# A change to a kernel

A Trainium2 kernel in Tile for eight cores. Each change is traced through the code before it is run; then its result is given, and at the end why.

## The inputs

From the reference program:

~~~python
D_MODEL = 1024
BATCH = 1
SEQ = 256
DEPTH = 1
N_META = 16
LEAD = 128
N_PAD = LEAD - N_META
M_HEADS = 4
M_HEAD_DIM = D_MODEL // M_HEADS
M_INNER = M_HEADS * M_HEAD_DIM
CONV_W = 4
CHUNK = 64
F_BIAS_LO = 3.0
F_BIAS_HI = 6.0
A_HEADS = 8
A_HEAD_DIM = D_MODEL // (2 * A_HEADS)
A_VDIM = 2 * A_HEAD_DIM
A_INNER = A_HEADS * A_VDIM
Q_BLOCK = 128
N_EXPERTS = 16
N_GROUPS = 4
EXPERTS_PER_GROUP = N_EXPERTS // N_GROUPS
TOP_K = 2
D_EXPERT = D_MODEL
DN_ALPHA = (2 * DEPTH) ** 0.25
DN_BETA = (8 * DEPTH) ** -0.25
LN_EPS = 1e-5
NEG = -1e30
SPLITS = (M_INNER, M_INNER, M_HEADS, M_HEADS, A_INNER, A_INNER, A_INNER, D_MODEL, D_MODEL)
D_IN = 7176
kernel_name = 'hybrid_mlstm_diffattn_groupmoe_block'
~~~

The reference program's inputs, by name, type and shape, before any split over the cores:

~~~text
x: bfloat16 [1, 256, 1024]
meta_tokens: bfloat16 [16, 1024]
ln_in_g: bfloat16 [1024]
ln_in_b: bfloat16 [1024]
w_in: bfloat16 [1, 1024, 7176]
conv_w: bfloat16 [1, 4, 1024]
conv_b: bfloat16 [1, 1024]
wq_m: bfloat16 [1, 4, 256, 256]
wk_m: bfloat16 [1, 4, 256, 256]
wv_m: bfloat16 [1, 4, 256, 256]
b_i: bfloat16 [1, 4]
b_f: bfloat16 [1, 4]
m_norm_g: bfloat16 [1, 1024]
lam_q1: bfloat16 [1, 64]
lam_k1: bfloat16 [1, 64]
lam_q2: bfloat16 [1, 64]
lam_k2: bfloat16 [1, 64]
a_norm_g: bfloat16 [1, 128]
w_branch_m: bfloat16 [1, 1024, 1024]
w_branch_a: bfloat16 [1, 1024, 1024]
w_out: bfloat16 [1, 1024, 1024]
ln1_g: bfloat16 [1, 1024]
ln1_b: bfloat16 [1, 1024]
ln2_g: bfloat16 [1, 1024]
ln2_b: bfloat16 [1, 1024]
w_router: bfloat16 [1024, 16]
router_bias: bfloat16 [16]
w_gate_e: bfloat16 [1, 16, 1024, 1024]
w_up_e: bfloat16 [1, 16, 1024, 1024]
w_down_e: bfloat16 [1, 16, 1024, 1024]
~~~

## The kernel

This version passes the check below. Parts that the changes do not touch are left out, as marked.

~~~python
import concourse.bass as bass
from concourse import mybir
BF, H, F = mybir.dt.bfloat16, mybir.dt.float16, mybir.dt.float32
AF = mybir.ActivationFunctionType
OP = mybir.AluOpType
AX = mybir.AxisListType
CORES = ("core_a", "core_b", "hbm")
HEADS = ("core_a", "core_b")
G8 = [list(range(8))]
ALPHA = 2.0 ** 0.25
EPS = 1e-5
CAP = 64
LAM0 = 0.8 - 0.6
NEG = -1e30
DEPTH = 4
HOLD = {18: "ya", 19: "ym", 24: "part", 29: "h1", 33: "ws"}
def input_shard_spec():
    return {
        "conv_w": (None, None, HEADS),
        "conv_b": (None, HEADS),
        "wq_m": (None, HEADS, None, None),
        "wk_m": (None, HEADS, None, None),
# ... lines 23 to 33 left out
def kernel(tc, ins, outs):
    nc = tc.nc
    pid = nc.partition_id()
    V, S, T, P, Y = nc.vector, nc.scalar, nc.tensor, nc.gpsimd, nc.sync
    TOK = ((0, 0, 16), (1, 16, 128), (2, 144, 128))
    with tc.sbuf_pool(name="sb", bufs=1) as sb, tc.psum_pool(name="ps", bufs=8) as ps, tc.manual_schedule():
        def bank(name, dt=F):
            return ps.tile([128, 512] if dt == F else [128, 1024], dt, name=name, tag="bank")
        def tl(name, shape, dt=F, tag=None):
            return sb.tile([128, *shape], dt, name=name, tag=tag or name)
        def warm(n, width=128):
            wb = bank("wb")
            for _ in range(n):
                T.matmul(wb[:, :width], lhsT=ones16[:, :128], rhs=ones16[:, :width], start=True, stop=True)
        sync = mybir.DependencyInfo(mybir.DependencyClass.Sync, mybir.DependencyReason.DATA)
        def after(inst, dep):
            tc.add_manual_dep(inst.ins, dep.ins.name, sync, reason="load order")
        win = ins["w_in"][0]
        def wload(name, n, start):
            t = tl(name, [8, n], BF, tag=name)
            Y.dma_start(out=t[:], in_=win[:, bass.ds(start, n)].rearrange("(k p) n -> p k n", p=128))
            return t
        ones16 = tl("ones16", [272], H)
        V.memset(ones16[:], 1.0)
        prow = sb.tile([16, 128], BF, name="prow")
        prow2 = sb.tile([16, 128], BF, name="prow2")
        V.memset(prow2[:], 0.0)
        xt = tl("xt", [2, 1024], BF, tag="xt")
        x3 = ins["x"][0].rearrange("(t p) d -> p t d", p=128)
        for c in range(2):
            Y.dma_start(out=xt[:, 0, c * 512 : c * 512 + 512], in_=x3[:, 0, c * 512 : c * 512 + 512])
        Y.dma_start(out=xt[:, 1], in_=x3[:, 1])
        S.preload_act_table_set("natural_log_exp_and_others")
        xme = tl("xme", [128], BF)
        S.dma_start(out=xme[:], in_=ins["meta_tokens"].rearrange("i (k d) -> (i k) d", k=8))
        S.dma_start(out=prow[0:8], in_=ins["ln_in_g"][:].rearrange("(k p) -> k p", p=128))
        S.dma_start(out=prow[8:16], in_=ins["ln_in_b"][:].rearrange("(k p) -> k p", p=128))
        I32 = mybir.dt.int32
        iof, io8, io32 = tl("iof", [128], H), tl("io8", [128], H), tl("io32", [128], H)
        pin, pii, pcl = tl("pin", [1], I32), tl("pii", [2], I32), tl("pcl", [3])
        kw = dict(allow_small_or_imprecise_dtypes=True)
        P.iota(pin[:], [[0, 1]], base=0, channel_multiplier=1)
        P.iota(iof[:], [[1, 128]], base=0, channel_multiplier=0, **kw)
        P.iota(io8[:], [[1, 16], [0, 8]], base=0, channel_multiplier=0, **kw)
        P.iota(io32[:], [[0, 4], [1, 32]], base=0, channel_multiplier=0, **kw)
        io4 = sb.tile([4, 128], H, name="io4")
        P.iota(io4[:], [[1, 4], [0, 32]], base=0, channel_multiplier=0, **kw)
        V.tensor_scalar(pii[:, 0:1], pin[:], 3, None, OP.logical_shift_right)
        V.tensor_scalar(pii[:, 1:2], pin[:], 31, None, OP.bitwise_and)
        V.tensor_copy(out=pcl[:, 0:1], in_=pin[:])
        V.tensor_copy(out=pcl[:, 1:3], in_=pii[:])
        id16t, tri = tl("id16", [128], H), tl("tri", [272], H)
        id16 = id16t[:]
        V.tensor_scalar(id16, iof[:], pcl[:, 0:1], None, OP.is_equal)
        a48s = tl("a48s", [256])
        V.tensor_scalar(a48s[:, 128:256], io8[:], pcl[:, 1:2], 0.125, OP.is_equal, OP.mult)
        idb = tl("idb", [128], BF)
        V.tensor_copy(out=idb[:], in_=id16)
        m3 = tl("m3", [384], BF)
        maskt = tl("maskt", [128], BF)
        maskd = maskt[:]
        iota1 = tl("iota1", [CAP], H)
        sel4 = sb.tile([4, 128], BF, name="sel4")
        P.dma_start(out=prow2[0:8], in_=ins["conv_w"][0].rearrange("t (j p) -> (t j) p", p=128))
# ... lines 98 to 109 left out
        def hload(name):
            t = tl(name, [2, 256], BF)
            Y.dma_start(out=t[:], in_=ins[name][0, 0].rearrange("(i p) e -> p i e", p=128))
            return t
# ... lines 114 to 125 left out
        def chunk(out, in_):
            d = Y.dma_start(out=out, in_=in_)
            n = len(chunks)
            if n in HOLD:
                held[HOLD[n]] = d
            if len(chunks) >= DEPTH:
                after(d, chunks[-DEPTH])
            chunks.append(d)
# ... lines 134 to 137 left out
        for c0, n in ((0, 512), (512, 256), (768, 256)):
            ks = 1024 // n
            for k in range(0, 8, ks):
                for e in range(2):
                    chunk(
                        we["w_down_e"][e][:, k : k + ks, c0 : c0 + n],
                        ins["w_down_e"][0, e, k * 128 : (k + ks) * 128, c0 : c0 + n].rearrange(
                            "(k p) n -> p k n", p=128
                        ),
                    )
        epst = tl("epst", [1])
        V.memset(epst[:], EPS)
        epsr = sb.tile([1, 131], F, name="epsr")
        V.memset(epsr[:, 0:128], 1.0)
        V.memset(epsr[:, 128:129], 0.0)
        V.memset(epsr[:, 129:130], EPS)
        V.memset(epsr[:, 130:131], 0.0)
        mh = tl("mh", [4])
        V.memset(mh[:], -0.5)
        zer = tl("zer", [272])
        zt = tl("zt", [3, 2])
        V.memset(zt[:], 0.0)
        nb2 = tl("nb2", [3, 2])
        V.memset(nb2[:], 0.0)
        xm = tl("xm", [2, 275], H)
        V.memset(xm[:, :, 0:3], 0.0)
        vm = tl("vm", [3, 257], H)
        V.memset(vm[:, :, 256:257], 1.0)
        sel = tl("sel", [1024], BF)
        def prsqrt(out, var, n, scale=1.0):
            ve = tl(out.tensor.name + "_ve", [4])
            V.tensor_scalar(ve[:, :n], var, scale, EPS, OP.mult, OP.add)
            P.tensor_tensor(out, ve[:, :n], mh[:, :n], OP.pow)
        def arsqrt(out, var):
            S.activation(out, var, AF.Ln, bias=epst[:])
            S.activation(out, out, AF.Exp, scale=-0.5)
        bif = sb.tile([1, 2], BF, name="bif")
        cbrow = sb.tile([1, 256], BF, name="cbrow")
        ea = tl("ea", [8, 256], H, tag="ea")
        em = tl("em", [8, 256], H, tag="em")
        comb = tl("comb", [2, 16])
        xn = tl("xn", [2, 1024], H, tag="xn")
        xnm = tl("xnm", [128], H)
        st = tl("st", [2, 6])
        mv = tl("mv", [2])
        rs0 = tl("rs0", [1])
        warm(44)
        for c in range(2):
            V.bn_stats(st[:, c], xt[:, 0, c * 512 : c * 512 + 512])
        V.bn_aggr(mv[:], st[:].rearrange("p c s -> p (c s)"))
        prsqrt(rs0[:], mv[:, 1:2], 1)
        P.dma_start(out=bif[:, 0:1], in_=ins["b_i"][:, :])
        P.dma_start(out=bif[:, 1:2], in_=ins["b_f"][:, :])
        P.dma_start(out=cbrow[:], in_=ins["conv_b"][:, :])
        mgb, mgc = tl("mgb", [2], BF), tl("mgc", [2])
        P.dma_start(out=mgb[:], in_=ins["m_norm_g"][0].rearrange("(p j) -> p j", j=2))
        lamt = sb.tile([1, 4, 64], BF, name="lamt")
        for n, nm in enumerate(["lam_q1", "lam_k1", "lam_q2", "lam_k2"]):
            P.dma_start(out=lamt[:, n], in_=ins[nm][:, :])
        sx = tl("sx", [2])
        S.activation(xn[:, 1], xt[:, 1], AF.Identity, accum_out=sx[:, 0:1])
        S.activation(xn[:, 1], xt[:, 1], AF.Square, accum_out=sx[:, 1:2])
        ms6, ms2 = tl("ms6", [6]), tl("ms2", [2])
        V.bn_stats(ms6[:], xme[:])
        V.bn_aggr(ms2[:], ms6[:])
        V.scalar_tensor_tensor(ms2[:, 1:2], ms2[:, 0:1], ms2[:, 0:1], ms2[:, 1:2], OP.mult, OP.add)
        pps = bank("pps", H)
        ppsb = pps[:].bitcast(BF)
        T.transpose(ppsb[:, :16], prow[:], idb[:16, :16])
        mp = bank("mp")
        T.matmul(mp[:, :2], lhsT=a48s[:, 128:256], rhs=ms2[:], start=True, stop=True)
        pcol = tl("pcol", [32])
        V.tensor_scalar(xn[:, 0], xt[:, 0], mv[:, 0:1], rs0[:], OP.subtract, OP.mult)
        m1x, nv1, rs1, mrs = tl("m1x", [2]), tl("nv1", [1]), tl("rs1", [1]), tl("mrs", [1])
        V.tensor_scalar(m1x[:], sx[:], 1.0 / 1024, None, OP.mult)
        V.scalar_tensor_tensor(nv1[:], m1x[:, 0:1], m1x[:, 0:1], m1x[:, 1:2], OP.mult, OP.subtract)
        V.tensor_copy(out=pcol[:, 0:16], in_=ppsb[:, :16])
        mm2, mvv = tl("mm2", [2]), tl("mvv", [1])
        V.tensor_copy(out=mm2[:], in_=mp[:, :2])
        V.scalar_tensor_tensor(mvv[:], mm2[:, 0:1], mm2[:, 0:1], mm2[:, 1:2], OP.mult, OP.subtract)
        tps = [[bank(f"tp{k}", H) for k in range(4)], [bank(f"tq{k}", H) for k in range(2)]]
        hT = tl("hT", [8, 272], H)
        def hslot(k, t):
            n = 4 if t else 2
            return tps[t][k // n][:, (k % n) * 128 : (k % n) * 128 + 128]
        def evac(eng, k, t):
            dst = hT[:, k, 16 + t * 128 : 144 + t * 128]
            if eng is S:
                S.activation(dst, hslot(k, t), AF.Identity, bias=pcol[:, 8 + k : 9 + k], scale=pcol[:, k : k + 1])
            else:
                V.tensor_scalar(dst, hslot(k, t), pcol[:, k : k + 1], pcol[:, 8 + k : 9 + k], OP.mult, OP.add)
        for k in (0, 4, 1, 5, 2, 6, 3, 7):
            T.transpose(hslot(k, 0), xn[:, 0, k * 128 : k * 128 + 128], id16)
        warm(20)
        T.transpose(ppsb[:, 16:32], prow2[:], idb[:16, :16])
        S.activation(rs1[:], nv1[:], AF.Ln, bias=epst[:], scale=-1.0)
        S.activation(rs1[:], rs1[:], AF.Exp, scale=-0.5)
        S.activation(mrs[:], mvv[:], AF.Ln, bias=epst[:], scale=-1.0)
        S.activation(mrs[:], mrs[:], AF.Exp, scale=-0.5)
        evac(V, 0, 0)
        V.tensor_scalar(xn[:, 1], xt[:, 1], m1x[:, 0:1], rs1[:], OP.subtract, OP.mult)
        for k in (1, 2, 3):
            evac(V, k, 0)
        V.tensor_scalar(xnm[:], xme[:], mm2[:, 0:1], mrs[:], OP.subtract, OP.mult)
        for k in (4, 5, 6, 7):
            evac(S, k, 0)
        for k in (4, 5, 6, 7, 0, 1, 2, 3):
            T.transpose(hslot(k, 1), xn[:, 1, k * 128 : k * 128 + 128], id16)
        warm(6)
        mt = bank("mt", H)
        T.transpose(mt[:, :128], xnm[:], id16)
        warm(18)
        V.tensor_copy(out=pcol[:, 16:32], in_=ppsb[:, 16:32])
        for k in (0, 1, 2, 3):
            evac(V, k, 1)
        for k in (4, 5, 6, 7):
            evac(S, k, 1)
        mtv = mt[:, :128].rearrange("p (i k) -> p k i", k=8)
        hm = tl("hm", [8, 16])
        V.tensor_tensor(hm[:], mtv, pcol[:, 0:8].unsqueeze(2).to_broadcast([128, 8, 16]), OP.mult)
        V.tensor_tensor(hT[:, :, 0:16], hm[:], pcol[:, 8:16].unsqueeze(2).to_broadcast([128, 8, 16]), OP.add)
        V.memset(zer[:], 0.0)
        V.memset(sel[:], 0.0)
        V.tensor_scalar(tri[:, 0:128], iof[:], pcl[:, 0:1], None, OP.is_ge)
        V.memset(tri[:, 128:272], 1.0)
        V.tensor_scalar(maskd, iof[:], pcl[:, 0:1], NEG, OP.is_gt, OP.mult)
        V.memset(m3[:, 0:128], NEG)
        V.tensor_scalar(m3[:, 128:256], iof[:], pcl[:, 0:1], NEG, OP.is_lt, OP.mult)
        V.memset(m3[:, 256:384], 0.0)
        V.tensor_scalar(a48s[:, 0:128], io32[:], pcl[:, 2:3], 0.25, OP.is_equal, OP.mult)
        V.tensor_scalar(sel4[:], io4[:], pcl[:4, 0:1], None, OP.is_equal)
        V.tensor_scalar(iota1[:], iof[:, :CAP], 1.0, None, OP.add)
        cc1 = tc.collective(replica_groups=G8, shared_outs=[ea[:].rearrange("p k f -> p (k f)"), em[:]], sems=2)
        cc = cc1.__enter__()
        V.tensor_copy(
            out=wva[:, :, 128:130],
            in_=w8[:].rearrange("p k (g h) -> p k g h", g=2)[:, :, :, bass.ds(head, 1)].rearrange("p k g h -> p k (g h)"),
        )
        P.tensor_copy(out=mgc[:], in_=mgb[:])
        hTo = tl("hTo", [8, 128], H)
        P.tensor_copy(out=hTo[:], in_=hT[:, :, bass.ds(half * 128 + 16, 128)])
        wr = tl("wr", [8, 16], BF)
        P.dma_start(out=wr[:].rearrange("p (k j) n -> p k (j n)", j=2), in_=ins["w_router"][:, :].rearrange("(k p j) n -> p k (j n)", p=128, j=2))
        rb = sb.tile([32, 16], BF, name="rb")
        P.dma_start(out=rb[:], in_=ins["router_bias"][:].unsqueeze(0).to_broadcast([32, 16]))
        lnrow = sb.tile([4, 4, 256], BF, name="lnrow")
        for n, nm in enumerate(["ln1_g", "ln1_b", "ln2_g", "ln2_b"]):
            src = ins[nm]
            src = src[:] if len(src.shape) == 1 else src[0]
            P.dma_start(out=lnrow[:, n], in_=src.rearrange("(q f) -> q f", q=4))
        lnp = tl("lnp", [4, 256], BF, tag="wo")
        s4a = tl("s4a", [8, 256], H, tag="xt")
        tok = tl("tok", [2, 1024], H, tag="xn")
        xps = []
        for j in range(2):
            xp = bank("xp")
            for k in range(8):
                T.matmul(xp[:, :272], lhsT=wxm[:, k, j * 128 : j * 128 + 128], rhs=hT[:, k], start=k == 0, stop=k == 7)
            (V.tensor_copy if j else S.copy)(out=xm[:, j, 3:275], in_=xp[:, :272])
        va = tl("va", [3, 128], H)
        for t, o, n in TOK:
            vp = bank("vp")
            for k in range(8):
                T.matmul(vp[:n, :130], lhsT=hT[:, k, o : o + n], rhs=wva[:, k], start=k == 0, stop=k == 7, skip_group_check=True)
                if k == 0:
                    T.matmul(
                        vp[:n, 128:130], lhsT=ones16[0:1, :n], rhs=bif[:], start=False, stop=False, skip_group_check=True
                    )
            V.tensor_copy(out=zt[:n, t], in_=vp[:n, 128:130])
            if t == 2:
                zabs, zmin = tl("zabs", [3]), tl("zmin", [3])
                V.scalar_tensor_tensor(zabs[:], zt[:, :, 1], -1.0, zt[:, :, 1], OP.mult, OP.min)
                V.tensor_scalar(zmin[:], zt[:, :, 1], 0.0, None, OP.min)
                ez, lz = tl("ez", [3]), tl("lz", [3])
                S.activation(ez[:], zabs[:], AF.Exp)
                S.activation(lz[:], ez[:], AF.Ln, bias=1.0)
            S.copy(out=va[:n, t], in_=vp[:n, :128])
        gates = tl("gates", [2, 3])
        V.tensor_copy(out=gates[:, 0], in_=zt[:, :, 0])
        V.tensor_tensor(gates[:, 1], lz[:], zmin[:], OP.subtract)
        ghl = tl("ghl", [2, 2, 3], H)
        V.tensor_copy(out=ghl[:, 0], in_=gates[:])
        V.tensor_tensor(ghl[:, 1], gates[:], ghl[:, 0], OP.subtract)
        dw = tl("dw", [8, 128], BF)
        for n in range(8):
            V.tensor_scalar(dw[:, n], idb[:], pcol[:, 16 + n : 17 + n], None, OP.mult)
        S.preload_act_table_set("exp_and_others")
        kap = bank("kap")
        for k in range(8):
            T.matmul(kap[:, :272], lhsT=wka[:, k], rhs=hT[:, k], start=k == 0, stop=k == 7)
        qaT = tl("qaT", [256], H)
        kaT = tl("kaT", [272], H)
        V.tensor_copy(out=kaT[:], in_=kap[:, :272])
        gbc = bank("gbc")
        gcol = bank("gcol")
        first = True
        for t, o, n in TOK:
            for z in range(2):
                T.matmul(
                    gbc[:, o:272], lhsT=ghl[:n, z, 1, t : t + 1].to_broadcast([n, 128]), rhs=tri[:n, 0 : 272 - o],
                    start=first, stop=False, skip_group_check=True,
                )
                first = False
                T.matmul(
                    gbc[:, o : o + n], lhsT=ghl[:n, z, 0, t : t + 1].to_broadcast([n, 128]), rhs=id16[:n, :n],
                    start=False, stop=t == 2 and z == 1, skip_group_check=True,
                )
        for t, o, n in TOK:
            for t2, o2, n2 in TOK[: t + 1]:
                lt = tri[:n2, 0:n] if t2 == t else tri[:n2, 128 : 128 + n]
                T.matmul(gcol[:n, 2 * t : 2 * t + 2], lhsT=lt, rhs=ghl[:n2, :, 1, t2], start=t2 == 0, stop=t2 == t)
        nbc = tl("nbc", [272])
        V.tensor_tensor_scan(nbc[:], gbc[:, :272], zer[:], 0.0, OP.max, OP.add)
        V.tensor_copy(out=nb2[:16, 0], in_=gcol[:16, 0:2])
        V.tensor_copy(out=nb2[:, 1:3].rearrange("p a b -> p (a b)"), in_=gcol[:, 2:6])
        nB = tl("nB", [3])
        V.tensor_tensor(nB[:], nb2[:, :, 0], nb2[:, :, 1], OP.add)
        Gc = tl("Gc", [3])
        V.tensor_tensor(Gc[:], nB[:], gates[:, 0], OP.add)
        nown = tl("nown", [128])
        V.tensor_copy(out=nown[:], in_=nbc[:, bass.ds(half * 128 + 16, 128)])
        earg = tl("earg", [2, 128])
        V.tensor_tensor(
            earg[:],
            m3[:, bass.ds(half * 128, 256)].rearrange("p (a b) -> p a b", a=2),
            nown[:].unsqueeze(1).to_broadcast([128, 2, 128]),
            OP.subtract,
        )
        lp, lsum = sb.tile([1, 2, 64], F, name="lp"), sb.tile([1, 2], F, name="lsum")
        lex, nl1, nlam = sb.tile([1, 2], F, name="lex"), sb.tile([1, 1], F, name="nl1"), tl("nlam", [1])
        for z in range(2):
            V.tensor_tensor_reduce(lp[:, z], lamt[:, 2 * z], lamt[:, 2 * z + 1], 1.0, 0.0, OP.mult, OP.add, lsum[:, z : z + 1])
        ET = tl("ET", [3, 128])
        qap = bank("qap")
        for k in range(8):
            T.matmul(qap[:, :256], lhsT=wqa[:, k], rhs=hT[:, k, 16:272], start=k == 0, stop=k == 7)
        S.mul(qaT[:], qap[:, :256], 0.125)
        S.activation(ET[:16, 0], nown[:16], AF.Exp, bias=Gc[:16, 0:1], scale=-1.0)
        S.activation(ET[:, 1], earg[:, 1], AF.Exp, bias=Gc[:, 1:2])
        S.activation(ET[:, 2], earg[:, 0], AF.Exp, bias=Gc[:, 2:3])
        S.activation(lex[:], lsum[:], AF.Exp)
        V.scalar_tensor_tensor(nl1[:], lex[:, 1:2], -LAM0, lex[:, 0:1], OP.add, OP.subtract)
        xc = tl("xc", [2, 272], H)
        cps = []
        def conv(j):
            cp = bank("cp")
            for tap in range(4):
                T.matmul(cp[:, :272], lhsT=dw[:, tap * 2 + j], rhs=xm[:, j, tap : tap + 272], start=tap == 0, stop=False)
            T.matmul(cp[:, :272], lhsT=cbrow[:, j * 128 : j * 128 + 128], rhs=ones16[0:1, :], start=False, stop=True)
            th = tl(f"th{j}", [272])
            S.activation(th[:], cp[:, :272], AF.Tanh, scale=0.5)
            cps.append((cp, th))
        def silu(j):
            cp, th = cps[j]
            V.scalar_tensor_tensor(xc[:, j], th[:], 1.0, cp[:, :272], OP.add, OP.mult)
        att, sss = [], []
        def scores(t):
            L = 144 + 128 * t
            nm, ax, sm = tl(f"nm{t}", [2]), tl(f"ax{t}", [2, 272], H), tl(f"sm{t}", [2])
            for z in range(2):
                s_ = bank("s_")
                T.matmul(
                    s_[:, :L], lhsT=qaT[z * 64 : z * 64 + 64, t * 128 : t * 128 + 128], rhs=kaT[z * 64 : z * 64 + 64, :L],
                    start=True, stop=False, skip_group_check=True,
                )
                T.matmul(s_[:, L - 128 : L], lhsT=idb[:], rhs=maskd, start=False, stop=True, skip_group_check=True)
                V.tensor_reduce(nm[:, z : z + 1], s_[:, :L], AX.X, OP.max, negate=True)
                sss.append(s_)
            att.append((ax, sm, nm))
        def exps(t):
            L = 144 + 128 * t
            ax, sm, nm = att[t]
            for z in range(2):
                S.activation(ax[:, z, :L], sss[2 * t + z][:, :L], AF.Exp, bias=nm[:, z : z + 1], accum_out=sm[:, z : z + 1])
        conv(0)
        scores(0)
# ... lines 414 to 420 left out
        V.tensor_copy(out=xco[:], in_=xc[:, :, bass.ds(half * 128 + 16, 128)])
        scores(1)
        V.tensor_copy(out=nlam[:], in_=nlp[:, 0:1])
# ... lines 424 to 444 left out
        def diag(t):
            rc = tl(f"rc{t}", [2])
            V.reciprocal(rc[:], att[t][1][:])
            dg = tl(f"dg{t}", [2, 128], H)
            V.tensor_scalar(dg[:, 0], id16, rc[:, 0:1], None, OP.mult)
            V.tensor_scalar(dg[:, 1], id16, rc[:, 1:2], nlam[:], OP.mult, OP.mult)
            dgs.append(dg)
# ... lines 452 to 467 left out
        def attend(t):
            o_ = bank("o_")
            for kt, o, n in TOK[: t + 2]:
                T.matmul(o_[:, :128], lhsT=ats[t][:n, kt], rhs=va[:n, kt], start=kt == 0, stop=kt == t + 1)
            S.activation(oa[:], o_[:, :128], AF.Square, accum_out=osq[:, t : t + 1])
            V.tensor_copy(out=orow[:, t], in_=o_[:, :128])
            ors = tl(f"ors{t}", [1])
            prsqrt(ors[:], osq[:, t : t + 1], 1, scale=1.0 / 128)
            ops.append(ors)
        sp = bank("sp")
# ... lines 478 to 481 left out
        WT = tl("WT", [3, 128], H)
# ... lines 483 to 491 left out
        weights_t(1)
        V.tensor_tensor_reduce(junk[:], nown[:], id16, 1.0, 0.0, OP.mult, OP.add, ncol[:])
        V.tensor_copy(out=nBo[:], in_=nB[:, bass.ds(half + 1, 1)])
        np_ = bank("num")
        for t, o, n in TOK:
            T.matmul(np_[:, :257], lhsT=WT[:n, t], rhs=vm[:n, t], start=t == 0, stop=t == 2)
        attend(0)
        S.activation(emn[:], ncol[:], AF.Exp, bias=nBo[:], scale=-1.0)
        attend(1)
        op_ = bank("op")
        for k in range(8):
            T.matmul(op_[:, :256], lhsT=hTo[:, k], rhs=wo[:, k], start=k == 0, stop=k == 7)
        to = tl("to", [256])
        S.activation(to[:], op_[:, :256], AF.Tanh, scale=0.5)
        tg = tl("tg", [2, 256])
        gps = []
        def gate(w):
            gp = bank("gp")
            for k in range(8):
                T.matmul(gp[:, :256], lhsT=w[:, k], rhs=hT[:, k, 16:272], start=k == 0, stop=k == 7)
            S.activation(tg[:, 1 - len(gps)], gp[:, :256], AF.Tanh, scale=0.5)
            gps.append(gp)
        gate(wgb)
        u, ust, umv, dn, urs = tl("u", [256]), tl("ust", [6]), tl("umv", [2]), tl("dn", [1]), tl("urs", [1])
        yaT = tl("yaT", [256], H)
        ytp = bank("yap")
        dgo = tl("dgo", [2, 128], H)
        for t in range(2):
            V.tensor_scalar(dgo[:, t], id16, ops[t][:], 1.0 - LAM0, OP.mult, OP.mult)
            T.matmul(ytp[:, t * 128 : t * 128 + 128], lhsT=orow[:, t], rhs=dgo[:, t], start=True, stop=True)
        V.scalar_tensor_tensor(u[:], to[:], 1.0, np_[:, :256], OP.add, OP.mult)
        V.tensor_copy(out=dn[:], in_=np_[:, 256:257])
        V.scalar_tensor_tensor(dn[:], dn[:], -1.0, dn[:], OP.mult, OP.max)
        V.bn_stats(ust[:], u[:])
        V.tensor_scalar(dn[:], dn[:], emn[:], 2.0 * EPS**0.5, OP.max, OP.mult)
        after(held["ya"], V.tensor_scalar(yaT[:], ytp[:, :256], pcol[:, 26:27], None, OP.mult))
        V.bn_aggr(umv[:], ust[:])
        V.scalar_tensor_tensor(dn[:], dn[:], dn[:], umv[:, 1:2], OP.mult, OP.add)
        gate(wga)
        eaf = ea[:].rearrange("p k f -> p (k f)")
        inc = cc.remote_dma_broadcast_einops(
            eaf, yaT[:], remote_sem=cc.sems[0], repeat="R (i u) f -> S (R i) (u f)", sizes=dict(i=16, u=8)
        )
        cc.wait_inc(cc.sems[0], inc, acquire=[eaf])
        P.tensor_tensor(urs[:], dn[:], mh[:, 0:1], OP.pow)
        warm(2, 256)
        for n in range(2):
            lnb = bank("lnb")
            T.matmul(
                lnb[:], lhsT=sel4[:], rhs=lnrow[:, 2 * n : 2 * n + 2].rearrange("p a b -> p (a b)"), start=True, stop=True
            )
            S.copy(out=lnp[:, 2 * n : 2 * n + 2].rearrange("p a b -> p (a b)"), in_=lnb[:])
        ym = tl("ym", [256], H)
        V.tensor_scalar(ym[:], u[:], umv[:, 0:1], urs[:], OP.subtract, OP.mult)
        ymT = tl("ymT", [256], H)
        tp = bank("ymp", H)
        for j in range(2):
            T.transpose(tp[:, j * 128 : j * 128 + 128], ym[:, j::2], id16)
        for j in range(2):
            ymt_op = V.tensor_scalar(
                ymT[:, j * 128 : j * 128 + 128], tp[:, j * 128 : j * 128 + 128], mgc[:, j : j + 1], None, OP.mult
            )
        after(held["ym"], ymt_op)
        inc = cc.remote_dma_broadcast_einops(em[:], ymT[:], remote_sem=cc.sems[1], repeat="R p f -> S p R f")
        cc.wait_inc(cc.sems[1], inc, acquire=[em[:]])
        cc1.__exit__(None, None, None)
        V.tensor_copy(out=sel[:, bass.ds(pid * 128, 128)], in_=idb[:])
        hc = tl("hc", [256], H)
        V.tensor_scalar(hc[:], hT[:, bass.ds(pid, 1), 16:272].rearrange("p a b -> p (a b)"), 2.0 * ALPHA, None, OP.mult)
        wps = []
        for t in range(2):
            for c in range(2):
                wp = bank("wp")
                T.matmul(wp[:], lhsT=hc[:, t * 128 : t * 128 + 128], rhs=sel[:, c * 512 : c * 512 + 512], start=True, stop=False)
                wps.append(wp)
        pa = bank("pa")
        for k in range(8):
            T.matmul(pa[:, :256], lhsT=wba[:, k], rhs=ea[:, k], start=k == 0, stop=k == 7)
        m2 = tl("m2", [256])
        V.scalar_tensor_tensor(m2[:], tg[:, 1], 1.0, pa[:, :256], OP.add, OP.mult)
        pms = [bank("pm"), bank("pm")]
        for t in range(2):
            for k in range(8):
                m, j = k // 2, k % 2
                T.matmul(
                    pms[t][:, :128], lhsT=wbm[:, k], rhs=em[:, 2 * m + t, j * 128 : j * 128 + 128], start=k == 0, stop=k == 7
                )
        m1 = tl("m1", [256])
        mg = tl("mg", [256], H)
        part = tl("part", [2, 1024], H, tag="part")
        cc2 = tc.collective(replica_groups=G8, shared_outs=[s4a[:]], sems=1)
        cc = cc2.__enter__()
        tss = [slice(0, 128), slice(128, 256)]
        for t, ts in enumerate(tss):
            V.scalar_tensor_tensor(m1[:, ts], tg[:, 0, ts], 1.0, pms[t][:, :128], OP.add, OP.mult)
            V.tensor_tensor(mg[:, ts], m1[:, ts], m2[:, ts], OP.add)
        for c in range(2):
            cs = slice(c * 512, c * 512 + 512)
            for t, ts in enumerate(tss):
                wp = wps[t * 2 + c]
                T.matmul(wp[:], lhsT=mg[:, ts], rhs=wout[:, cs], start=False, stop=True)
                if t:
                    part_op = S.mul(part[:, t, cs], wp[:], 0.5)
                else:
                    V.tensor_scalar(part[:, t, cs], wp[:], 0.5, None, OP.mult)
        after(held["part"], part_op)
        def a2a(dst, src, q, sem):
            return cc.remote_dma_broadcast_einops(
                dst[q * 32 : q * 32 + 32], src[:, :, q * 256 : q * 256 + 256], remote_sem=sem,
                rearrange="R (S i) t f -> S (t i) R f", sizes=dict(S=8, i=16),
            )
        def agt(dst, src, q, sem):
            return cc.remote_dma_broadcast_einops(
                dst[:, :, q * 256 : q * 256 + 256], src[q * 32 : q * 32 + 32], remote_sem=sem,
                repeat="R (t i) f -> S (R i) t f", sizes=dict(i=16, t=2),
            )
        inc = sum(a2a(s4a, part, n, cc.sems[0]) for n in range(4))
        cc.wait_inc(cc.sems[0], inc, acquire=[s4a[:]])
        cc2.__exit__(None, None, None)
        warm(16, 256)
        def ln4(r, g, b, nm, outs_):
            q = bank(nm + "q")
            T.matmul(q[:, :3], lhsT=epsr[:, 0:128], rhs=epsr[:, 128:131], start=True, stop=False)
            s6, m2_ = tl(nm + "s6", [6]), tl(nm + "m2", [3])
            V.bn_stats(s6[:], r)
            V.bn_aggr(m2_[:, 0:2], s6[:])
            V.tensor_scalar(m2_[:, 2:3], m2_[:, 0:1], -1.0, None, OP.mult)
            V.scalar_tensor_tensor(m2_[:, 1:2], m2_[:, 0:1], m2_[:, 0:1], m2_[:, 1:2], OP.mult, OP.add)
            warm(4, 256)
            T.matmul(q[:, :3], lhsT=a48s[:, 0:128], rhs=m2_[:], start=False, stop=True)
            ve, r4 = tl(nm + "ve", [1]), tl(nm + "r4", [1])
            V.tensor_scalar(ve[:], q[:, 2:3], q[:, 0:1], q[:, 1:2], OP.mult, OP.add)
            P.tensor_tensor(r4[:], ve[:], mh[:, 0:1], OP.pow)
            y = tl(nm + "y", [256])
            V.scalar_tensor_tensor(y[:], r, q[:, 0:1], g, OP.subtract, OP.mult)
            for o in outs_:
                last = V.scalar_tensor_tensor(o, y[:], r4[:], b, OP.mult, OP.add)
            return last
        sa = bank("sa")
# ... lines 631 to 637 left out
        cc.wait_inc(cc.sems[0], inc, acquire=[tok[:].rearrange("p t d -> p (t d)")])
        warm(8, 256)
        h1T = tl("h1T", [2, 128], H)
        hp = bank("h1p", H)
        for f in range(2):
            T.transpose(hp[:, f * 128 : f * 128 + 128], h1h[:, f::2], id16)
        V.tensor_copy(out=h1T[:].rearrange("p a b -> p (a b)"), in_=hp[:, :256])
        lgb = bank("lgp")
        lgp = lgb[:32, :16]
        for k in range(8):
            T.matmul(lgp, lhsT=h1T[:, k % 2, (k // 2) * 32 : (k // 2) * 32 + 32], rhs=wr[:, k], start=k == 0, stop=k == 7)
        warm(30, 256)
        def small(nm, *shape):
            return sb.tile([32, *shape], F, name=nm)
        mx = small("mx", 1)
        V.tensor_reduce(mx[:], lgp, AX.X, OP.max, negate=True)
        ex, sme = small("ex", 16), small("sme", 1)
        S.activation(ex[:], lgp, AF.Exp, bias=mx[:], accum_out=sme[:])
        rsel = small("rsel", 16)
        V.scalar_tensor_tensor(rsel[:], rb[:], sme[:], ex[:], OP.mult, OP.add)
        top, top2, gs, ing = small("top", 8), small("top2", 8), small("gs", 4), small("ing", 4)
        V.max(top[:], rsel[:])
        V.tensor_reduce(gs[:], rsel[:].rearrange("p (g e) -> p g e", e=4), AX.X, OP.max)
        V.tensor_scalar(ing[:], gs[:], top[:, 0:1], NEG, OP.is_lt, OP.mult)
        V.tensor_tensor(
            rsel[:].rearrange("p (g e) -> p g e", e=4), rsel[:].rearrange("p (g e) -> p g e", e=4),
            ing[:].unsqueeze(2).to_broadcast([32, 4, 4]), OP.add,
        )
        V.max(top2[:], rsel[:])
        wt, ws, cm = small("wt", 16), small("ws", 1), small("cm", 16)
        V.scalar_tensor_tensor(wt[:], rsel[:], top2[:, 1:2], ex[:], OP.is_ge, OP.mult, accum_out=ws[:])
        after(held["ws"], V.reciprocal(ws[:], ws[:]))
        V.tensor_scalar(cm[:], wt[:], ws[:], None, OP.mult)
# ... lines 671 to 676 left out
        mk = tl("mk", [2, 2], H)
        V.tensor_scalar(mk[:], comb[:, :, bass.ds(pid * 2, 2)], 0.0, None, OP.is_gt)
        cown = tl("cown", [2, 2])
        V.tensor_copy(out=cown[:], in_=comb[:, :, bass.ds(pid * 2, 2)])
        pp = bank("pp")
        T.matmul(pp[:, 0:2], lhsT=tri[:, :128], rhs=mk[:, 0], start=True, stop=True)
        T.matmul(pp[:, 2:4], lhsT=ones16[:, :128], rhs=mk[:, 0], start=True, stop=False)
        T.matmul(pp[:, 2:4], lhsT=tri[:, :128], rhs=mk[:, 1], start=False, stop=True)
        T.matmul(pp[:, 4:6], lhsT=ones16[:, :128], rhs=mk[:, 0], start=True, stop=False)
        T.matmul(pp[:, 4:6], lhsT=ones16[:, :128], rhs=mk[:, 1], start=False, stop=True)
        warm(5, 256)
        mk4 = tl("mk4", [4])
        V.tensor_copy(out=mk4[:], in_=mk[:].rearrange("p t e -> p (t e)"))
        oh = tl("oh", [2, 2, CAP], H)
        pw = tl("pw", [2, 2, CAP], H)
        for t in range(2):
            for e in range(2):
                n = 2 * t + e
                V.tensor_scalar(oh[:, t, e], iota1[:], pp[:, n : n + 1], mk4[:, n : n + 1], OP.is_equal, OP.mult)
        for t in range(2):
            for e in range(2):
# ... lines 698 to 714 left out
        cnt = sb.tile([1, 1], mybir.dt.int32, name="cnt")
# ... lines 716 to 718 left out
        V.tensor_scalar(ah1[:], h1h[:], ALPHA, None, OP.mult)
        hx = tl("hx", [2, 8, CAP], H, tag="wqa")
        pwT = tl("pwT", [256], H)
        def transpose_pw(pwT, pw):
            tp = bank("pwp", H)
            for t in range(2):
                T.transpose(tp[:, t * 128 : t * 128 + 128], pw[:, t].rearrange("p a b -> p (a b)"), id16)
            V.tensor_copy(out=pwT[:], in_=tp[:, :256])
        def gate_up(hx, xg, e, mid=None):
            gp = bank("gp_")
            ups = [bank("up_"), bank("up_")]
            for k in range(8):
                for j in range(8):
                    T.matmul(
                        gp[:, j * CAP : j * CAP + CAP], lhsT=we["w_gate_e"][e][:, k, j * 128 : j * 128 + 128],
                        rhs=xg[:, k, e * CAP : e * CAP + CAP],
                        start=k == 0 and j == 0, stop=k == 7 and j == 7, skip_group_check=True,
                    )
            for z in range(2):
                for k in range(8):
                    for j in range(4):
                        T.matmul(
                            ups[z][:, j * CAP : j * CAP + CAP],
                            lhsT=we["w_up_e"][e][:, k, (z * 4 + j) * 128 : (z * 4 + j) * 128 + 128],
                            rhs=xg[:, k, e * CAP : e * CAP + CAP],
                            start=k == 0 and j == 0, stop=k == 7 and j == 3, skip_group_check=True,
                        )
# ... lines 746 to 755 left out
        P.memset(ovf[:].rearrange("p t d -> p (t d)"), 0.0)
        oh2, pw2 = tl("oh2", [2, 2, CAP], H, tag="wk_m"), tl("pw2", [2, 2, CAP], H, tag="wq_m")
        xg2, hx2, pwT2 = tl("xg2", [8, 128], H, tag="wka"), tl("hx2", [2, 8, CAP], H, tag="wva"), tl("pwT2", [256], H, tag="wv_m")
        hrow = tl("hrow", [512], H, tag="kT")
        sg2 = tl("sg2", [512], F, tag="sg")
        def more():
            with tc.If(many > CAP), tc.For_i(1, (many + CAP - 1) // CAP):
                V.tensor_scalar(pos2[:], pos2[:], float(-CAP), None, OP.add)
                for t in range(2):
                    for e in range(2):
                        V.tensor_scalar(oh2[:, t, e], iota1[:], pos2[:, 2 * t + e : 2 * t + e + 1], None, OP.is_equal)
                        V.tensor_scalar(pw2[:, t, e], oh2[:, t, e], cown[:, t, e : e + 1], None, OP.mult)
                gather(xg2, oh2)
                transpose_pw(pwT2, pw2)
                for f in range(2):
                    fs = slice(f * 512, f * 512 + 512)
                    pg, pu = bank("pg"), bank("pu")
                    for pt, nm in ((pg, "w_gate_e"), (pu, "w_up_e")):
                        for k in range(8):
                            for e in range(2):
                                T.matmul(
                                    pt[e * CAP : e * CAP + CAP, :], lhsT=xg2[:, k, e * CAP : e * CAP + CAP],
                                    rhs=we[nm][e][:, k, fs], start=k == 0, stop=k == 7,
                                )
# ... lines 780 to 788 left out
                for c in range(2):
                    yp2 = bank("yp2")
                    for j in range(8):
                        for e in range(2):
                            T.matmul(
                                yp2[e * CAP : e * CAP + CAP, :], lhsT=hx2[:, e, j],
                                rhs=we["w_down_e"][e][:, j, c * 512 : c * 512 + 512], start=j == 0, stop=j == 7,
                            )
                    S.copy(out=hrow[:], in_=yp2[:])
                    for t in range(2):
                        wp = bank("wp3")
                        T.matmul(wp[:], lhsT=pwT2[:, t * 128 : t * 128 + 128], rhs=hrow[:], start=True, stop=True)
                        V.tensor_tensor(ovf[:, t, c * 512 : c * 512 + 512], ovf[:, t, c * 512 : c * 512 + 512], wp[:], OP.add)
        ye = tl("ye", [1024], H, tag="wgb")
        part2 = tl("part2", [2, 1024], H, tag="part")
# ... lines 804 to 810 left out
        def down(c, js):
            n = pieces[c].stop - pieces[c].start
            for j, e in js:
                T.matmul(
                    yps[c][e * CAP : e * CAP + CAP, :n], lhsT=hx[:, e, j],
                    rhs=we["w_down_e"][e][:, j, pieces[c]], start=j == 0, stop=j == 7,
                )
            if (7, 1) in js:
                S.copy(out=ye[:, pieces[c]], in_=yps[c][:, :n])
        def scatter(c):
            cs, n = pieces[c], pieces[c].stop - pieces[c].start
            wp = [bank("wp2"), bank("wp2")]
            if c:
                T.matmul(wp[1][:, :n], lhsT=id16, rhs=ovf[:, 1, cs], start=True, stop=False)
            for t in range(2):
                T.matmul(wp[t][:, :n], lhsT=pwT[:, t * 128 : t * 128 + 128], rhs=ye[:, cs], start=t == 0 or c == 0, stop=True)
            V.tensor_tensor(part2[:, 0, cs], wp[0][:, :n], ovf[:, 0, cs], OP.add)
            if c:
                S.copy(out=part2[:, 1, cs], in_=wp[1][:, :n])
            else:
                V.tensor_tensor(part2[:, 1, cs], wp[1][:, :n], ovf[:, 1, cs], OP.add)
        down(0, skew[:9])
        many = nc.values_load(
# ... lines 834 to 847 left out
        cc4.__exit__(None, None, None)
        warm(14, 256)
        for r in range(8):
            T.matmul(sb2[:, :256], lhsT=id16, rhs=s4b[:, r], start=False, stop=r == 7)
        fo = tl("fo", [256], BF)
        ln4(sb2[:, :256], lnp[:, 2], lnp[:, 3], "l2", [fo[:]])
        res = tl("res", [2, 1024], BF, tag="em")
        cc5 = tc.collective(replica_groups=G8, shared_outs=[res[:].rearrange("p t d -> p (t d)")], sems=2)
        cc = cc5.__enter__()
# ... lines 857 to 864 left out
~~~

## The check

Each version is built for the chip and then run in the instruction-level simulator with its race detector on. The run must end, and the outputs must be finite and agree with the reference within bounds. A version can fail by a data race, a semaphore race, a deadlock, NaN or inf, wrong values, a read of memory that it has not written, or a refusal by the build. The simulator fills memory that was never written with NaN and refuses most reads of bytes that still belong to an earlier tile. Tile gives a tile its slot at its first write; tiles of one tag take their slots in the order in which the code first writes them, while other ready work may be reordered; a deadlock over slots is found when the kernel is built.

## Change 1, to the kernel above

~~~diff
--- before.py
+++ after.py
@@ -181,7 +181,7 @@
         st = tl("st", [2, 6])
         mv = tl("mv", [2])
         rs0 = tl("rs0", [1])
-        warm(44)
+        warm(38)
         for c in range(2):
             V.bn_stats(st[:, c], xt[:, 0, c * 512 : c * 512 + 512])
         V.bn_aggr(mv[:], st[:].rearrange("p c s -> p (c s)"))
@@ -195,26 +195,20 @@
         for n, nm in enumerate(["lam_q1", "lam_k1", "lam_q2", "lam_k2"]):
             P.dma_start(out=lamt[:, n], in_=ins[nm][:, :])
         sx = tl("sx", [2])
-        S.activation(xn[:, 1], xt[:, 1], AF.Identity, accum_out=sx[:, 0:1])
+        V.tensor_scalar(em[:, 0:4].rearrange("p a b -> p (a b)"), xt[:, 1], 1.0, 0.0, OP.mult, OP.add, accum_out=sx[:, 0:1])
         S.activation(xn[:, 1], xt[:, 1], AF.Square, accum_out=sx[:, 1:2])
         ms6, ms2 = tl("ms6", [6]), tl("ms2", [2])
         V.bn_stats(ms6[:], xme[:])
-        V.bn_aggr(ms2[:], ms6[:])
-        V.scalar_tensor_tensor(ms2[:, 1:2], ms2[:, 0:1], ms2[:, 0:1], ms2[:, 1:2], OP.mult, OP.add)
         pps = bank("pps", H)
         ppsb = pps[:].bitcast(BF)
         T.transpose(ppsb[:, :16], prow[:], idb[:16, :16])
-        mp = bank("mp")
-        T.matmul(mp[:, :2], lhsT=a48s[:, 128:256], rhs=ms2[:], start=True, stop=True)
         pcol = tl("pcol", [32])
         V.tensor_scalar(xn[:, 0], xt[:, 0], mv[:, 0:1], rs0[:], OP.subtract, OP.mult)
+        V.bn_aggr(ms2[:], ms6[:])
+        V.scalar_tensor_tensor(ms2[:, 1:2], ms2[:, 0:1], ms2[:, 0:1], ms2[:, 1:2], OP.mult, OP.add)
         m1x, nv1, rs1, mrs = tl("m1x", [2]), tl("nv1", [1]), tl("rs1", [1]), tl("mrs", [1])
         V.tensor_scalar(m1x[:], sx[:], 1.0 / 1024, None, OP.mult)
         V.scalar_tensor_tensor(nv1[:], m1x[:, 0:1], m1x[:, 0:1], m1x[:, 1:2], OP.mult, OP.subtract)
-        V.tensor_copy(out=pcol[:, 0:16], in_=ppsb[:, :16])
-        mm2, mvv = tl("mm2", [2]), tl("mvv", [1])
-        V.tensor_copy(out=mm2[:], in_=mp[:, :2])
-        V.scalar_tensor_tensor(mvv[:], mm2[:, 0:1], mm2[:, 0:1], mm2[:, 1:2], OP.mult, OP.subtract)
         tps = [[bank(f"tp{k}", H) for k in range(4)], [bank(f"tq{k}", H) for k in range(2)]]
         hT = tl("hT", [8, 272], H)
         def hslot(k, t):
@@ -226,20 +220,27 @@
                 S.activation(dst, hslot(k, t), AF.Identity, bias=pcol[:, 8 + k : 9 + k], scale=pcol[:, k : k + 1])
             else:
                 V.tensor_scalar(dst, hslot(k, t), pcol[:, k : k + 1], pcol[:, 8 + k : 9 + k], OP.mult, OP.add)
+        V.tensor_copy(out=pcol[:, 0:16], in_=ppsb[:, :16])
         for k in (0, 4, 1, 5, 2, 6, 3, 7):
             T.transpose(hslot(k, 0), xn[:, 0, k * 128 : k * 128 + 128], id16)
+        mp = bank("mp")
+        T.matmul(mp[:, :2], lhsT=a48s[:, 128:256], rhs=ms2[:], start=True, stop=True)
         warm(20)
         T.transpose(ppsb[:, 16:32], prow2[:], idb[:16, :16])
+        evac(S, 4, 0)
         S.activation(rs1[:], nv1[:], AF.Ln, bias=epst[:], scale=-1.0)
         S.activation(rs1[:], rs1[:], AF.Exp, scale=-0.5)
+        evac(V, 0, 0)
+        V.tensor_scalar(xn[:, 1], xt[:, 1], m1x[:, 0:1], rs1[:], OP.subtract, OP.mult)
+        mm2, mvv = tl("mm2", [2]), tl("mvv", [1])
+        V.tensor_copy(out=mm2[:], in_=mp[:, :2])
+        V.scalar_tensor_tensor(mvv[:], mm2[:, 0:1], mm2[:, 0:1], mm2[:, 1:2], OP.mult, OP.subtract)
+        for k in (1, 2, 3):
+            evac(V, k, 0)
         S.activation(mrs[:], mvv[:], AF.Ln, bias=epst[:], scale=-1.0)
         S.activation(mrs[:], mrs[:], AF.Exp, scale=-0.5)
-        evac(V, 0, 0)
-        V.tensor_scalar(xn[:, 1], xt[:, 1], m1x[:, 0:1], rs1[:], OP.subtract, OP.mult)
-        for k in (1, 2, 3):
-            evac(V, k, 0)
         V.tensor_scalar(xnm[:], xme[:], mm2[:, 0:1], mrs[:], OP.subtract, OP.mult)
-        for k in (4, 5, 6, 7):
+        for k in (5, 6, 7):
             evac(S, k, 0)
         for k in (4, 5, 6, 7, 0, 1, 2, 3):
             T.transpose(hslot(k, 1), xn[:, 1, k * 128 : k * 128 + 128], id16)
@@ -256,17 +257,6 @@
         hm = tl("hm", [8, 16])
         V.tensor_tensor(hm[:], mtv, pcol[:, 0:8].unsqueeze(2).to_broadcast([128, 8, 16]), OP.mult)
         V.tensor_tensor(hT[:, :, 0:16], hm[:], pcol[:, 8:16].unsqueeze(2).to_broadcast([128, 8, 16]), OP.add)
-        V.memset(zer[:], 0.0)
-        V.memset(sel[:], 0.0)
-        V.tensor_scalar(tri[:, 0:128], iof[:], pcl[:, 0:1], None, OP.is_ge)
-        V.memset(tri[:, 128:272], 1.0)
-        V.tensor_scalar(maskd, iof[:], pcl[:, 0:1], NEG, OP.is_gt, OP.mult)
-        V.memset(m3[:, 0:128], NEG)
-        V.tensor_scalar(m3[:, 128:256], iof[:], pcl[:, 0:1], NEG, OP.is_lt, OP.mult)
-        V.memset(m3[:, 256:384], 0.0)
-        V.tensor_scalar(a48s[:, 0:128], io32[:], pcl[:, 2:3], 0.25, OP.is_equal, OP.mult)
-        V.tensor_scalar(sel4[:], io4[:], pcl[:4, 0:1], None, OP.is_equal)
-        V.tensor_scalar(iota1[:], iof[:, :CAP], 1.0, None, OP.add)
         cc1 = tc.collective(replica_groups=G8, shared_outs=[ea[:].rearrange("p k f -> p (k f)"), em[:]], sems=2)
         cc = cc1.__enter__()
         V.tensor_copy(
@@ -304,6 +294,15 @@
                         vp[:n, 128:130], lhsT=ones16[0:1, :n], rhs=bif[:], start=False, stop=False, skip_group_check=True
                     )
             V.tensor_copy(out=zt[:n, t], in_=vp[:n, 128:130])
+            if t == 0:
+                V.memset(zer[:], 0.0)
+                V.tensor_scalar(tri[:, 0:128], iof[:], pcl[:, 0:1], None, OP.is_ge)
+                V.memset(tri[:, 128:272], 1.0)
+            if t == 1:
+                V.tensor_scalar(maskd, iof[:], pcl[:, 0:1], NEG, OP.is_gt, OP.mult)
+                V.memset(m3[:, 0:128], NEG)
+                V.tensor_scalar(m3[:, 128:256], iof[:], pcl[:, 0:1], NEG, OP.is_lt, OP.mult)
+                V.memset(m3[:, 256:384], 0.0)
             if t == 2:
                 zabs, zmin = tl("zabs", [3]), tl("zmin", [3])
                 V.scalar_tensor_tensor(zabs[:], zt[:, :, 1], -1.0, zt[:, :, 1], OP.mult, OP.min)
@@ -363,6 +362,7 @@
             nown[:].unsqueeze(1).to_broadcast([128, 2, 128]),
             OP.subtract,
         )
+        V.tensor_scalar(sel4[:], io4[:], pcl[:4, 0:1], None, OP.is_equal)
         lp, lsum = sb.tile([1, 2, 64], F, name="lp"), sb.tile([1, 2], F, name="lsum")
         lex, nl1, nlam = sb.tile([1, 2], F, name="lex"), sb.tile([1, 1], F, name="nl1"), tl("nlam", [1])
         for z in range(2):
@@ -555,6 +555,9 @@
         inc = cc.remote_dma_broadcast_einops(em[:], ymT[:], remote_sem=cc.sems[1], repeat="R p f -> S p R f")
         cc.wait_inc(cc.sems[1], inc, acquire=[em[:]])
         cc1.__exit__(None, None, None)
+        V.memset(sel[:], 0.0)
+        V.tensor_scalar(a48s[:, 0:128], io32[:], pcl[:, 2:3], 0.25, OP.is_equal, OP.mult)
+        V.tensor_scalar(iota1[:], iof[:, :CAP], 1.0, None, OP.add)
         V.tensor_copy(out=sel[:, bass.ds(pid * 128, 128)], in_=idb[:])
         hc = tl("hc", [256], H)
         V.tensor_scalar(hc[:], hT[:, bass.ds(pid, 1), 16:272].rearrange("p a b -> p (a b)"), 2.0 * ALPHA, None, OP.mult)
~~~

### Trace

1. The diff in order.
 - `warm(44)` becomes `warm(38)`: one tile of tag "bank", six fewer matmuls.
 - ACT's Identity pass into `xn[:, 1]` becomes a DVE `tensor_scalar` into `em[:, 0:4]`, with `accum_out=sx[:, 0:1]`.
 - `bn_aggr(ms2)` and its `scalar_tensor_tensor` move below the `xn[:, 0]` write. The `mp` bank and matmul move below the eight t=0 transposes. The `pcol[:, 0:16]` copy moves to just before those transposes.
 - `evac(S, 4, 0)` moves ahead of the `rs1` Ln. `mm2`/`mvv` go after the `xn[:, 1]` normalisation, and the `mrs` pair follows `evac(V, 1..3, 0)`.
 - Eleven DVE constant writes move: `zer`, `tri` to t==0; `maskd`, `m3` to t==1; `sel4` after `earg`; `sel`, `a48s[:, 0:128]`, `iota1` after `cc1.__exit__`.

2. New DVE instruction: operand legality. The input `xt[:, 1]` is [128, 1024] BF16 in SBUF. The output `em[:, 0:4].rearrange("p a b -> p (a b)")` is 4*256 = 1024 fp16, contiguous because `em` is [8, 256]. `sx[:, 0:1]` is fp32, [128, 1]. Shapes agree, and there is one tensor input.
 - Is the accumulated value still the sum? The expression is x*1.0+0.0. If the accumulator adds results it is sum(x); if op1 is the reducing operation, that is add with start 0.0, which is also sum(x). Both readings give what Identity's accumulator gave. `m1x = sx/1024` is therefore the mean and mean square as before.

3. Does `sx` keep its writers? Column 0 comes from DVE, column 1 from ACT's `AF.Square`. They are disjoint bytes, and the reader `m1x[:]` depends on both, one of them across engines; Tile tracks that access. `xn[:, 1]` now has one scratch writer, Square, followed by the DVE normalisation, which reads `rs1` and so already follows Square through `sx`, `nv1`.

4. Is `em` safe as scratch, being in `shared_outs` of `cc1`? The local write precedes `cc1.__enter__()` in code order.
 - Could a peer's `em` broadcast land before this DVE write ends? A peer sends `ymT` after `cc.wait_inc(cc.sems[0], ...)`, which needs the `ea` pieces of all its sources.
 - This core's piece `yaT` comes from `orow`, from attention, from `hT`, from `xn[:, 1]`, which needs `m1x`, which reads `sx[:, 0:1]`, the accumulator of the very instruction writing `em`. The DVE write also depends on nothing remote.
 - Stale accumulation is not possible either: the broadcast fills all eight R rows `S p R f` of [8, 256], and `pms` reads after `wait_inc(..., acquire=[em[:]])`. The four scratch rows are overwritten. Closed by the data chain, with the collective's handling of shared outputs on top.

5. Bank slots, eight of them. First writes are now: wb1, pps, tp0, tp2, tp1, tp3 (from k order 0,4,1,5,2,6,3,7 with `k // 2`), mp, wb2, tq1, tq0, wb3, mt, wb4.
 - The first eight fill eight slots. tq1 (k=4 first) can take wb1's, which only PE used. tq0 can take wb2's once its 20 matmuls end; if slots were taken in rotation it would take pps, freed by `pcol[:, 16:32]`.
 - Does that rotation case cycle? The copy needs the second `ppsb` transpose, earlier on PE, and DVE's `xnm`, which needs `mrs`, `mvv`, `mp`; `mp` is earlier on PE. No need of tq0 appears. wb3 then waits for tp0 or mp, both freed by DVE work that needs no later PE work. In the old order tq1 and tq0 were ninth and tenth as well.

6. Engine queues as a wait graph.
 - DVE: `em`, `ms6`, `xn0`, `ms2`, `m1x`, `nv1`, `pcol` copy, evac 0, `xn1`, `mm2`, `mvv`, evac 1-3, `xnm`.
 - ACT: Square, evac 4, `rs1` pair, `mrs` pair, evac 5-7.
 - evac 4 needs `pcol` (DVE, a copy that reads the pps transpose and is queued behind `m1x`, which needs Square) and tp2. `rs1` needs `nv1`, issued before `pcol`. DVE `xn1` needs `rs1`, which sits behind evac 4, which needs the earlier DVE `pcol` copy and tp2, whose transposes read the earlier `xn0`. `mrs` needs `mvv`, before evac 1. `xnm` needs `mrs`. Every edge points to an earlier entry; the graph has no cycle.

7. PSUM conflicts: the Trainium skill's PSUM page says two engines on one bank and quadrant at once raise a collision, reads against reads included. evac 4 on ACT reads tp2, while DVE evac 0 reads tp0. DVE 1 is tp0 and 2, 3 are tp1; ACT 5 is tp2 and 6, 7 are tp3. The engines are disjoint by bank.
 - tp2 is written by k=4 then k=5 on PE; evac 4 is coded after both, and Tile's bank-level dependency orders it. The `pcol[:, 0:16]` read of pps precedes PE's write of `ppsb[:, 16:32]` in code, so that write waits for it. `mp` is read by DVE alone, after one matmul.

8. `mp` data: `a48s[:, 128:256]` is still written in the prologue. `ms2` is completed before the matmul is coded. `mm2`, `mvv` are written before `mrs` and `xnm` read them.

9. Constants, first reader of each.
 - `tri`, t==0: first read is `gbc` after the TOK loop. `zer`, t==0: the `nbc` scan. `m3`, t==1: `earg`. `maskd`, t==1: `scores(0)`. The loop has t = 0, 1, 2, so each branch runs once.
 - `sel4`: read by `lnb` much later; `io4` and `pcl` are old.
 - `sel`: the memset precedes the `bass.ds(pid * 128, 128)` copy on DVE, then `wps` matmuls read all 1024 columns. `a48s[:, 0:128]`: read in `ln4`, after cc2. `iota1`: read in `oh`, and in `more` later.
 - Lines 414-420, 424-444, 452-467, 478-481 and 483-491 are left out; a reader of `sel`, `iota1` or that half of `a48s` there cannot be excluded. The printed uses all come later.

10. Could the V work inside the TOK loop disturb `vp`? `zt` is copied, then constants written to SBUF, then `S.copy` reads vp. DVE and ACT reads of that bank are ordered by Tile; the constants touch no PSUM.

11. Is the ACT table set still right? Identity, Square, Ln and Exp all ran under the same preloaded set before; only their order differs. Fewer warm matmuls alter no data, since `wb` is never read.

12. Weighing. The riskiest new access is the scratch write into `em`, a buffer peers write remotely; it closes on `accum_out=sx[:, 0:1]`, which makes this core's `yaT`, and so every peer's `em` send, follow it. The moved constants all precede their printed readers, and neither banks nor queues cycle. The forecast is a pass, with residual doubt over left-out readers.

Verdict before the run: it passes the check (chance of passing: 88 in 100).

### Result

The version passed the check.

## Why change 1 passed

A near version read memory that it had not written, or went out of bounds:

~~~text
concourse.bass_interp.WorkerFailure: Worker process crashed during simulation: 1 (exit code 1), 2 (exit code 1), 3 (exit code 1), 4 (exit code 1), 5 (exit code 1), 6 (exit code 1), 7 (exit code 1), 8 (exit code 1)
Worker 1 raised RuntimeError: Attempt to read data for sbuf tensor mrs_334 (id: 76) accessed memory that's uninitialized
(The other workers' errors are in this exception's `raised`, and on stderr.)
~~~

From that version to this one:

~~~diff
--- before.py
+++ after.py
@@ -238,7 +238,7 @@
         for k in (1, 2, 3):
             evac(V, k, 0)
-        V.tensor_scalar(xnm[:], xme[:], mm2[:, 0:1], mrs[:], OP.subtract, OP.mult)
         S.activation(mrs[:], mvv[:], AF.Ln, bias=epst[:], scale=-1.0)
         S.activation(mrs[:], mrs[:], AF.Exp, scale=-0.5)
+        V.tensor_scalar(xnm[:], xme[:], mm2[:, 0:1], mrs[:], OP.subtract, OP.mult)
         for k in (5, 6, 7):
             evac(S, k, 0)
~~~

The easiest break was in the meta-token chain, whose pieces the change moves separately. `xnm` reads `mrs[:]` as a per-partition scalar, and `mrs` is filled only by the two ACT lines `S.activation(mrs[:], mvv[:], AF.Ln, ...)` and `S.activation(mrs[:], mrs[:], AF.Exp, scale=-0.5)`. In this version both stand above `V.tensor_scalar(xnm[:], xme[:], mm2[:, 0:1], mrs[:], ...)`, and `mm2` and `mvv` are written above them in turn.

The near version differs only in putting the `xnm` line above the pair. Dependencies are taken from the order in which the code states accesses, so that read had no earlier writer to wait for. The message names it: "sbuf tensor mrs_334 ... accessed memory that's uninitialized". The deciding rule, a read needs its writer stated before it, comes from the code order and the message.

The other new risk, scratch in `em`, is not closed by data: `accum_out=sx[:, 0:1]` belongs to the instruction that writes `em`, and `sx` leads through `m1x`, `xn[:, 1]` and `hT` to this core's `yaT`, but a peer's send of `ymT` needs nothing gathered in `ea`. `cc.wait_inc(cc.sems[0], inc, acquire=[eaf])` holds no engine; later accesses of `ea` wait for the count. The scratch write stands above `cc1.__enter__()`, which has `em[:]` in `shared_outs`; that likely orders it before any peer's send.

On a chip. No chip run of this version is shown, and a pass in the simulator leaves that open.

The trace in hindsight. The forecast was right. Steps 6 and 8 decided it: "`xnm` needs `mrs`" and "`mm2`, `mvv` are written before `mrs` and `xnm` read them".

Step 4 is false in "needs the `ea` pieces of all its sources" as a condition on sending `ymT`: `cc.wait_inc` executes nothing by default, and `ymT` comes from `ym`, `u` and `np_`, not from `ea`. Its conclusion "Closed by the data chain" falls with that, and so does step 12's "and so every peer's `em` send, follow it". What likely protects `em` is that its scratch write precedes `cc1.__enter__()`, with `em[:]` in `shared_outs`.

Step 5 guessed at slot choice. Step 9 left readers in omitted lines open; the pass settles that doubt for the simulator.

To carry over. When a change moves a statistics chain line by line, check for each small tile, such as `mrs`, that its writers still stand above the first reader in code order.
